# A change to a kernel

A Trainium2 kernel in raw Bass. Each change is traced through the code before it is run; then its result is given, and at the end why.

## The inputs

From the reference program:

~~~python
D_MODEL = 1024
BATCH = 1
SEQ = 512
DEPTH = 2
CHUNK = 64
EPS = 1e-6
PLE_DIM = 256
D_FF = 2816
FFN_RES = 0.5
N_EVEN = (DEPTH + 1) // 2
N_ODD = DEPTH // 2
GLA_HEADS = 4
GLA_V = D_MODEL // 2
GLA_DV = GLA_V // GLA_HEADS
GLA_QK = GLA_V // 2
GLA_DK = GLA_QK // GLA_HEADS
GLA_RANK = 16
GLA_GATE_TEMP = 16.0
LRU_WIDTH = D_MODEL // 2
LRU_BLOCKS = 8
LRU_BW = LRU_WIDTH // LRU_BLOCKS
CONV_W = 4
LRU_C = 8.0
MIX0_SPLITS = [int(c) for c in np.cumsum([GLA_QK, GLA_QK, GLA_V, GLA_V, GLA_RANK, LRU_WIDTH])]
MIX0_COLS = 2 * GLA_QK + 2 * GLA_V + GLA_RANK + 2 * LRU_WIDTH
MIX0_OUT = GLA_V + LRU_WIDTH
HG_DK = 128
HG_HEADS = D_MODEL // HG_DK
HG_DV = 128
HG_K = HG_HEADS * HG_DK
HG_V = HG_HEADS * HG_DV
MIX1_SPLITS = [HG_K, 2 * HG_K, 2 * HG_K + HG_V]
MIX1_COLS = 2 * HG_K + 2 * HG_V
MLA_HEADS = 8
QK_NOPE_DIM = 64
QK_ROPE_DIM = 32
V_HEAD_DIM = 64
Q_LORA_RANK = 256
KV_LORA_RANK = 128
QK_HEAD_DIM = QK_NOPE_DIM + QK_ROPE_DIM
D_ATTN = MLA_HEADS * V_HEAD_DIM
def setup_inputs(seed=0):
    out = dict(first_inputs(seed))
    for name, value in second_inputs(seed + 1).items():
        if name != "x":
            out[name + "_2"] = value
    return out
def setup_inputs(seed=0):
    import zlib
    import numpy as np
    out = dict(_drawn_inputs(seed))
    spreads = {}
    factors = {'ple_norm': 4.833,
     'gla_gate_bias': 3.187,
     'gla_head_norm': 2.734,
     'lru_conv_b': 2.976,
     'lru_ba': 8.0,
     'lru_bx': 8.0,
     'hgrn_lb_logits': 8.0,
     'hgrn_head_norm': 2.746,
     'norm2_w_2': 2.731,
     'b_ada_2': 3.376,
     'q_a_norm_w_2': 8.0,
     'kv_a_norm_w_2': 8.0,
     'q_nope_norm_w_2': 8.0,
     'q_pe_norm_w_2': 8.0,
     'k_nope_norm_w_2': 8.0,
     'k_pe_norm_w_2': 8.0,
     'conv_b_2': 8.0,
     'd_skip_2': 3.068,
     'ssd_norm_w_2': 4.032}
    for name, (base, spread) in spreads.items():
        noise = np.random.default_rng([zlib.crc32(name.encode()), seed]).standard_normal(out[name].shape)
        drawn = base * np.exp(spread * noise) if base else spread * noise
        out[name] = __import__('jax').numpy.asarray(drawn.astype(out[name].dtype))
    for name, factor in factors.items():
        out[name] = (out[name] * factor).astype(out[name].dtype)
    return out
~~~

## The kernel

This version passes the check below. Parts that the changes do not touch are left out, as marked.

~~~python
import numpy as np
from contextlib import ExitStack
import concourse.bass as bass
from concourse import mybir
F32 = mybir.dt.float32
F32R = mybir.dt.float32r
I32 = mybir.dt.int32
ALU = mybir.AluOpType
ACT = mybir.ActivationFunctionType
AX = mybir.AxisListType
MUL, ADD, SUB, MAX, MIN = ALU.mult, ALU.add, ALU.subtract, ALU.max, ALU.min
D, S, NF, FT, EPS = 1024, 512, 2816, 22, 1e-6
# ... lines 13 to 25 left out
        assert key in self.value, key
# ... lines 27 to 29 left out
    def then_inc(self, sig, key, by=1):
        sig.count(key, by)
        self.engine.prev = (sig, key)
        if self.inst is not None:
            self.inst.then_inc(sig.sem, by)
# ... lines 35 to 37 left out
    def wait_ge(self, sig, key):
        if self.e is None:
            return
        v = sig.value[key]
        if self.seen.get(sig.sem.name, 0) < v:
            self.seen[sig.sem.name] = v
            self.e.wait_ge(sig.sem, v)
    def own(self):
        if self.prev is not None:
            self.wait_ge(*self.prev)
# ... lines 48 to 62 left out
    def f(self, out, in_, func, **kw):
        return self.issue(lambda e: e.activation(out, in_, func, **kw))
class Vector(Engine):
    def tt(self, out, a, b, op):
        return self.issue(lambda e: e.tensor_tensor(out, a, b, op))
# ... lines 68 to 73 left out
    def copy(self, out, a):
        return self.issue(lambda e: e.tensor_copy(out, a))
    def recip(self, out, a):
        return self.issue(lambda e: e.reciprocal(out, a))
# ... lines 78 to 88 left out
class Tensor(Engine):
    def mm(self, out, l, r, start=True, stop=True):
        return self.issue(lambda e: e.matmul(out, l, r, start=start, stop=stop, skip_group_check=True))
    def tr(self, out, in_, ident):
        return self.issue(lambda e: e.transpose(out, in_, ident))
# ... lines 94 to 117 left out
def build(nc, I, out):
    with ExitStack() as ctx:
# ... lines 120 to 135 left out
        ch, _ = sb("ch", [128, 8, S], F32R, o_a)
        cl, _ = sb("cl", [128, 8, S], F32R, o_a + 8 * S * 4)
# ... lines 138 to 140 left out
        VT, _ = sb("VT", [128, 3 * 128])
        identr, _ = sb("ident", [128, 128], F32R)
        ident = identr[:, :].bitcast(F32)
# ... lines 144 to 148 left out
        R, _ = sb("R", [128, S])
# ... lines 150 to 156 left out
        G, _ = sb("G", [128, 8])
        small, _ = sb("small", [128, 160])
        assert off[0] <= nc.sbuf_top, (off[0], nc.sbuf_top)
        psum = [ctx.enter_context(nc.psum_tensor(f"ps{i}", [128, S], F32)) for i in range(8)]
        def A(i, n=1):
            return ar[:, i, :] if n == 1 else ar[:, i:i + n, :]
# ... lines 163 to 167 left out
        one = small[:, 55:56]
# ... lines 169 to 172 left out
        t8 = [small[:, 72 + 8 * i:80 + 8 * i] for i in range(6)]
# ... lines 174 to 177 left out
        tok4 = "p (b n) -> p b n"
# ... lines 179 to 186 left out
        formed = signal("pe_formed")
# ... lines 188 to 190 left out
        lo_part, x_new, summed, worked = signal("lo_part"), signal("x_new"), signal("summed"), signal("worked")
# ... lines 192 to 203 left out
        def wide(key, name, W, c0, n, first=0, k0=0, kt=8):
# ... lines 205 to 335 left out
        for name, key in (("q_nope", 'q_nope_norm_w_2'), ("k_nope", 'k_nope_norm_w_2')):
            vec(name, 2, n=2, pieces=[((0, 2, 0, 64), I[key]), ((0, 2, 64, 128), I[key])])
        for name, key in (("dt_bias", 'dt_bias_2'), ("a_log", 'a_log_2'), ("d_skip", 'd_skip_2')):
            vec(name, 2, n=2, pieces=[((0, 2, 32, 40), I[key])])
        def vectors(queue, tile):
            for i, (t, dst, src) in enumerate(vec_moves):
# ... lines 342 to 347 stand in the diff
            return VT[:, vec_at[name] + i:vec_at[name] + i + 1]
        def cols(name, i, n):
            return VT[:, vec_at[name] + i:vec_at[name] + i + n]
        xs_in = ar[:, 0:8, :].rearrange("p (b h) n -> p b (h n)", b=4)
# ... lines 352 to 357 left out
        class Banks:
            def __init__(self, pe):
                self.pe, self.turn, self.held, self.kept = pe, 0, set(), {}
            def take(self, key, hold=False, freed=None):
                while self.turn % 8 in self.held:
                    self.turn += 1
                b = self.turn % 8
                self.turn += 1
                bank_of[key] = b
                if b in self.kept:
                    self.pe.wait_ge(*self.kept[b])
                if freed is None:
                    emptied[b].expect(key)
                self.kept[b] = freed or (emptied[b], key)
                if hold:
                    self.held.add(b)
                return psum[b]
            def drop(self, key):
                self.held.discard(bank_of[key])
        def ps(key):
            return psum[bank_of.get(key, 0)]
        def left(key):
            return emptied[bank_of.get(key, 0)]
        def left_of(key):
            return (left(key), key)
        def pe_program(e):
# ... lines 384 to 386 left out
            def step(g):
                if g in ada_due:
# ... lines 389 to 391 left out
                    pe.tr(b[:, 0:128], adab[:, 0:128], ident[:, :])
                    pe.tr(b[:, 128:256], adab[:, 128:256], ident[:, :]).then_inc(formed, ("ada", i))
# ... lines 394 to 399 left out
            def operand(key, k):
                pe.wait_ge(hi_part, (*key, k))
                pe.wait_ge(lo_part, (*key, k))
            def freed(s, name):
# ... lines 404 to 407 left out
            def begin(s, names, ah, al, key, ks=range(8)):
                bs = []
                for k in ks:
                    for i, n in enumerate(names):
                        g = G_of[(s, *n)]
                        if i == len(bs):
                            step(g)
                            begun.add(g)
                            bs.append(banks.take((s, *n), True, freed(s, n)))
                        b = bs[i]
                        hi, lo = weights(g, k)
                        operand(key, k)
                        done = pe.three(b[:, :], hi[:, k, :], lo[:, k, :], ah[:, k, :], al[:, k, :], k == ks[0], k == ks[-1])
                        if k == ks[-1]:
                            done.then_inc(used, g)
# ... lines 423 to 479 left out
            def entered(s):
# ... lines 481 to 500 left out
                pe.mm(row[:, 0:424], one.to_broadcast([128, 128]), adab[:, 0:424]).then_inc(formed, (s, "row"))
# ... lines 502 to 504 left out
            def opened(s, names):
# ... lines 506 to 511 left out
                for k in range(8):
# ... lines 513 to 525 left out
                    if k == 3:
# ... lines 527 to 529 left out
                        pe.tr(b[:, 128:256], adab[:, 128:256], ident[:, :]).then_inc(formed, (s, "c"))
            def enter(s):
# ... lines 532 to 534 left out
                if s[0] in DEFERRED:
                    if s[0] == "ple":
                        praw = ar[:, 24:26, :].rearrange("p a n -> p (a n)").rearrange("p (b c) -> p b c", b=4)
                        pe.wait_ge(misc_in, (s, "in"))
                        for c in range(2):
# ... lines 540 to 542 left out
                            done.then_inc(formed, (s, "pt", c))
# ... lines 544 to 644 left out
            def mix0(s, nxt):
# ... lines 646 to 651 left out
                vt = A(22, 4)
# ... lines 653 to 827 left out
            def mix2(s, nxt):
# ... lines 829 to 832 left out
                vt = A(39, 4)
# ... lines 834 to 861 left out
                for sd in range(2):
# ... lines 863 to 865 left out
                    for k in range(4):
                        r = slice(128 * k, 128 * k + 128)
                        b = banks.take((s, "qu", sd, k))
                        for j in range(2):
                            operand((s, "a"), j)
                            pe.mm(b[:, 0:384], ch[:, j, r], lo[:, j, :], j == 0, False)
                            pe.mm(b[:, 0:384], cl[:, j, r], hi[:, j, :], False, False)
                            done = pe.mm(b[:, 0:384], ch[:, j, r], hi[:, j, :], False, j == 1)
# ... lines 874 to 881 left out
                for k in range(4):
                    done = pe.tr(b[0:96, 128 * k:128 * k + 128], Tt[:, k, 320:416], ident[:, :])
# ... lines 884 to 887 left out
                def PT(hd, k):
                    i = hd % 2
                    if k == 2:
                        return A(2)[:, 256 * i:256 * i + 256]
                    t = A((0, 9)[i] + (k > 0))
                    return t if k == 0 else t[:, 0:384] if k == 1 else t[:, 384:512]
                def QK(hd):
                    return (A(3), A(11)) if hd % 2 else (R[:, :], T1[1][:, :])
                def heads_turned(hd):
                    b = banks.take((s, "qt", hd))
                    pe.wait_ge(worked, (s, "qkn", hd // 4))
                    for k in range(4):
                        done = pe.tr(b[0:96, 128 * k:128 * k + 128], Qt[:, k, 96 * hd:96 * hd + 96], ident[:, :])
                    done.then_inc(formed, (s, "qt", hd))
                    if hd % 2 == 0:
                        b = banks.take((s, "kt", hd))
                        for k in range(4):
                            done = pe.tr(b[:, 128 * k:128 * k + 128], Kt[:, k, 64 * hd:64 * hd + 128], ident[:, :])
                        done.then_inc(formed, (s, "kt", hd))
                def scores(hd):
# ... lines 908 to 915 left out
                    pe.mm(b[:, :].rearrange(tok4, b=4)[:, 0:4:3, :], identr[:, :], above[:, :].unsqueeze(1).to_broadcast([128, 2, 128]),
# ... lines 917 to 923 left out
                def turn(hd):
                    b1 = None
                    pe.wait_ge(*left_of((s, "sc", hd, 1)))
                    for k in (0, 1, 3, 2):
                        b = b1 if k == 3 else banks.take((s, "pt", hd, k))
                        if k == 1:
                            b1 = b
                        o = (0, 0, 0, 384)[k]
                        for q in range(k, 4):
                            c = o + 128 * (q - k)
# ... lines 934 to 949 stand in the diff
                    xd = [sp[:, 4 + i, :] for i in range(4)]
                    W = [d.rearrange(tok4, b=4) for d in xd]
                    Bt = [sp[:, 8, :], sp[:, 9, :]]
                    PV = [None, sp[:, 10, :], sp[:, 11, :], sp[:, 12, :]]
# ... lines 954 to 957 left out
                    for a, src in enumerate((sq[1], ad)):
                        for k in range(4):
                            c = 32 * a + 8 * k
                            done = pe.tr(b[:, c:c + 8], src[32:40, 128 * k:128 * k + 128], ident[32:40, 32:40])
# ... lines 962 to 964 left out
                    pe.mm(b[:, 0:32], one.to_broadcast([128, 128]), sq[0][:, 0:32]).then_inc(formed, (s, "ends"))
                    def turned(t):
# ... lines 967 to 969 left out
                        for k in range(4):
                            done = pe.tr(b[:, 128 * k:128 * k + 128], src[:, 128 * k:128 * k + 128], ident[:, :])
# ... lines 972 to 979 left out
                    def weigh(t):
                        pe.wait_ge(hi_part, (s, "ad"))
                        pe.wait_ge(lo_part, (s, "ad"))
                        pe.wait_ge(worked, (s, "X3"))
                        for hd in (2 * t, 2 * t + 1):
                            b = banks.take((s, "w", hd))
                            pe.mm(b[:, :], X3[:, 64 * hd:64 * hd + 1].to_broadcast([128, 128]), parts, True, False)
                            pe.mm(b[:, :].rearrange(tok4, b=4), above[:, :], identr[:, :].unsqueeze(1).to_broadcast([128, 4, 128]),
# ... lines 988 to 1036 left out
                    for k in range(4):
                        done = pe.tr(b[:, 128 * k:128 * k + 128], E2[1][:, 128 * k:128 * k + 128], ident[:, :])
# ... lines 1039 to 1064 left out
                heads_turned(0)
                product(s, ("xb", 3), hh, hl, h)
                for hd in range(10):
                    if hd < 8:
                        scores(hd)
# ... lines 1070 to 1088 stand in the diff
                out_product(s, nxt, False)
            def constants():
                b = banks.take("vt12")
                pe.wait_ge(vec_in[1], "all")
                pe.wait_ge(vec_in[2], "all")
                pe.tr(b[:, 0:128], V[:, 0, :], ident[:, :])
                pe.tr(b[:, 128:256], V[:, 1, :], ident[:, :])
                pe.tr(b[:, 256:384], V[:, 2, :], ident[:, :]).then_inc(formed, "vt12")
# ... lines 1097 to 1106 left out
            bs = [banks.take(("xin", t), freed=arrived(t)) for t in range(8)]
            pe.wait_ge(curved, "ident")
            pe.wait_ge(pooled, "consts")
            for _ in range(4):
                pe.mm(bs[0][:, 0:128], ident[:, :], ones[:, :])
            for k in range(4):
                pe.wait_ge(x_in[k], "all")
                for t, b in enumerate(bs):
                    done = pe.tr(b[:, 128 * k:128 * k + 128], xs_in[:, k, 128 * t:128 * t + 128], ident[:, :])
# ... lines 1116 to 1120 left out
            pe.tr(b[:, 0:32], V[0:32, 0, :], ident[0:32, 0:32]).then_inc(formed, "vt0")
            b = banks.take("awake", freed=arrived(1))
            for _ in range(14):
                pe.mm(b[:, 0:128], ident[:, :], ones[:, :])
# ... lines 1125 to 1127 left out
            for i, s in enumerate(STAGES):
# ... lines 1129 to 1131 left out
        def act_program(e):
# ... lines 1133 to 1136 left out
            def step(g):
                while at[0] < len(mms) and at[0] <= g + 2:
# ... lines 1139 to 1144 left out
                    act.f(hi, src, ACT.Copy).then_inc(hi_split, i)
# ... lines 1146 to 1151 left out
            def begin(s, names):
                for n in names:
                    step(G_of[(s, *names[0])])
                    begun.add(G_of[(s, *n)])
# ... lines 1156 to 1172 left out
            def norm_tile(s, t):
# ... lines 1174 to 1178 left out
                act.f(hh[:, t, :], x[:, t, :], ACT.Copy, scale=col(name, i + t)).then_inc(hi_part, (s, "h", t))
            def gained(nxt, t):
# ... lines 1181 to 1185 left out
                act.f(hh[:, t, :], x[:, t, :], ACT.Copy, scale=G[:, t:t + 1]).then_inc(hi_part, (s, "h0", t))
# ... lines 1187 to 1220 left out
            def enter(s):
# ... lines 1222 to 1224 left out
                if s[0] in DEFERRED:
# ... lines 1226 to 1231 left out
                    if s[0] == "ple":
# ... lines 1233 to 1236 left out
                        for c in range(4):
                            r = slice(512 * c, 512 * c + 512)
                            act.f(wh4[:, r], wraw[:, r], ACT.Copy).then_inc(hi_part, (s, "pw", c))
                        for c in range(2):
                            act.wait_ge(formed, (s, "pt", c))
                            act.f(ch[:, c, :], ps((s, "pt", c))[:, :], ACT.Copy).then_inc(hi_part, (s, "p", c))
# ... lines 1243 to 1245 left out
                    act.f(R[:, :], ps(("al", s))[:, :], ACT.Copy).then_inc(left(("al", s)), ("al", s))
# ... lines 1247 to 1255 left out
                act.f(R[:, :], ps(("al", s))[:, :], ACT.Copy).then_inc(left(("al", s)), ("al", s))
            def output():
                bufs = [T1[0], T1[1], T3[0], T3[1], sq[0], sq[1], acc, R]
                for t in range(8):
# ... lines 1260 to 1263 left out
                    if t % 2:
                        act.wait_ge(formed, ("res", t))
                        act.f(bufs[t][:, :], ps(("res", t))[:, :], ACT.Copy).then_inc(left(("res", t)), ("res", t))
            shown = []
            def ffn(s, nxt):
                for j in range(11):
                    for a in range(2):
# ... lines 1271 to 1275 left out
                        elif j == 0:
                            act.wait_ge(*left_of((s, "w1", t)))
                            act.wait_ge(*left_of((s, "c")))
                            act.f(T1[a][:, :], T1[a][:, :], ACT.Silu, bias=t8[4][:, a:a + 1]).then_inc(curved, (s, "g", t))
# ... lines 1280 to 1283 left out
                    for a in range(2):
# ... lines 1285 to 1287 left out
                        act.f(uh[:, t, :], T3[a][:, :], ACT.Copy).then_inc(hi_part, (s, "u", t))
# ... lines 1289 to 1328 left out
            def final(s, nxt):
                entered(nxt)
                act.wait_ge(formed, ("al", s))
                act.f(R[:, :], ps(("al", s))[:, :], ACT.Copy).then_inc(left(("al", s)), ("al", s))
            def part(key, src, dst):
                act.f(dst, src, ACT.Copy).then_inc(hi_part, key)
            def mix0(s, nxt):
# ... lines 1336 to 1340 left out
                def decay():
# ... lines 1342 to 1361 left out
                    for t in range(2):
                        act.wait_ge(formed, (s, "kt", t))
                        act.f(kdt[:, :, 128 * t:128 * t + 128], ps((s, "kt", t))[:, :].rearrange("p (b n) -> p b n", b=4),
                              ACT.Copy).then_inc(left((s, "kt", t)), (s, "kt", t))
# ... lines 1366 to 1529 left out
            def mix2(s, nxt):
                l = s[1]
                Tt, Kt, vt = A(4, 4), A(34, 4), A(39, 4)
# ... lines 1533 to 1537 left out
                def convolved(t):
# ... lines 1539 to 1542 left out
                    act.f(T3[t % 2][:, :], ps((s, "xb", t))[:, :], ACT.Copy).then_inc(left((s, "xb", t)), (s, "xb", t))
                act.wait_ge(formed, (s, "row"))
                act.f(A(12)[:, 0:424], ps((s, "row"))[:, 0:424], ACT.Copy).then_inc(left((s, "row")), (s, "row"))
# ... lines 1546 to 1548 left out
                for c in (2, 0, 1):
                    act.wait_ge(formed, (s, "tt", c))
                    scale = col("q_a", 2 * l + c) if c < 2 else col("kv_a", l)
                    act.f(ch[:, c, :], ps((s, "tt", c))[:, :], ACT.Copy, scale=scale).then_inc(hi_part, (s, "a", c))
# ... lines 1553 to 1562 left out
                for k in range(4):
# ... lines 1564 to 1568 left out
                    act.f(vt[:, k, :], ps((s, "v", k))[:, :], ACT.Copy, scale=rv[:, k:k + 1]).then_inc(left((s, "v", k)), (s, "v", k))
# ... lines 1570 to 1582 left out
                def gate(t):
# ... lines 1584 to 1586 left out
                    act.f(A(24 + t), ps((s, "z", t))[:, :], ACT.Copy).then_inc(left((s, "z", t)), (s, "z", t))
                step(G_of[(s, "qu", 0)])
                for k in range(4):
# ... lines 1590 to 1593 left out
                    act.f(Qt[:, k, 0:384], ps((s, "qu", 0, k))[:, 0:384], ACT.Copy).then_inc(left((s, "qu", 0, k)), (s, "qu", 0, k))
# ... lines 1595 to 1604 left out
                act.f(T1[1][64:96, :], ps((s, "kpe"))[64:96, :], ACT.Copy).then_inc(curved, (s, "kpe"))
                act.f(A(11)[64:96, :], ps((s, "kpe"))[64:96, :], ACT.Copy).then_inc(left((s, "kpe")), (s, "kpe"))
# ... lines 1607 to 1609 left out
                def PT(hd, k):
                    i = hd % 2
                    return A(2)[:, 256 * i:256 * i + 256] if k == 2 else A((0, 9)[i] + (k > 0))
                def heads_turned(hd):
# ... lines 1614 to 1617 left out
                    act.f(T1[1][0:64, :], ps(key)[0:64, :], ACT.Copy, scale=kq[0:64, :]).then_inc(curved, key)
                    act.f(A(11)[0:64, :], ps(key)[64:128, :], ACT.Copy, scale=kq[64:128, :]).then_inc(left(key), key)
                def scores(hd):
                    m = t8[hd % 3]
                    for q in (0, 2, 3, 1):
                        act.wait_ge(worked, (s, "min", hd, q or 2))
# ... lines 1624 to 1630 stand in the diff
                        if q:
                            key = (s, "sc", hd, 0 if q == 2 else q)
                            e.then_inc(left(key), key)
                        else:
                            e.then_inc(curved, (s, "sc", hd, 0))
                def turn(hd):
                    for k in (0, 2):
# ... lines 1638 to 1644 stand in the diff
                    al = als[:, 0:32].rearrange("p (b h) -> p b h", b=4)
                    cd = als[:, 32:64].rearrange("p (b h) -> p b h", b=4)
                    de = als[:, 64:96].rearrange("p (b h) -> p b h", b=4)
                    nacs = T1[0][:, 32:64].rearrange("p (b h) -> p b h", b=4)
# ... lines 1649 to 1651 left out
                    def turned(t):
                        act.wait_ge(formed, (s, "xt", t))
                        act.f(Bt[t - 4], ps((s, "xt", t))[:, :], ACT.Copy).then_inc(left((s, "xt", t)), (s, "xt", t))
                    def weigh(t):
                        for hd in (2 * t, 2 * t + 1):
# ... lines 1657 to 1659 left out
                            W = xd[hd % 4].rearrange(tok4, b=4)
# ... lines 1661 to 1678 left out
                    act.f(hl[:, 6, :], A(43), ACT.Copy).then_inc(hi_part, (s, "ad"))
# ... lines 1680 to 1717 left out
                convolved(3)
                for hd in range(10):
                    if hd < 8:
                        scores(hd)
# ... lines 1722 to 1727 stand in the diff
                while next(ssd, 0):
                    pass
# ... lines 1730 to 1737 stand in the diff
                begin(s, [("out", 0), ("out", 1)])
                out_product(s, nxt, True)
            def constants():
                act.wait_ge(left("vt12"), "vt12")
                act.f(c_act, cols("c", 0, 8), ACT.Silu).then_inc(curved, "c_act")
                yield from apart()
                a0, a1, a2 = (t8[i][:, 0:4] for i in range(3))
# ... lines 1745 to 1751 left out
                act.f(t8[1], t8[1], ACT.Exp).then_inc(curved, "lb0")
                act.f(t8[2], t8[2], ACT.Exp).then_inc(curved, "lb1")
# ... lines 1754 to 1756 left out
                act.f(lnlb, t8[5], ACT.Ln).then_inc(curved, "lnlb")
# ... lines 1758 to 1768 left out
            act.wait_ge(pooled, "ident")
            act.f(identr[:, :], ident0, ACT.Copy).then_inc(curved, "ident")
# ... lines 1771 to 1773 left out
            act.f(above[:, :], above0, ACT.Copy).then_inc(curved, "above")
            def copied(t):
                act.wait_ge(formed, ("xin", t))
                act.f(x[:, t, :], ps(("xin", t))[:, :], ACT.Copy).then_inc(curved, ("xin", t))
            def split(g, half):
                hi, _, src, key = slices(g, half)
                act.wait_ge(*((raw_in[0], 0) if half else (first_in, "all")))
                act.f(hi, src, ACT.Copy).then_inc(hi_split, key)
# ... lines 1782 to 1803 left out
            for i, s in enumerate(STAGES):
# ... lines 1805 to 1807 left out
        def dve_program(e):
# ... lines 1809 to 1866 left out
            def begin(s, names):
                for n in names:
                    step(G_of[(s, *names[0])])
                    begun.add(G_of[(s, *n)])
# ... lines 1871 to 1890 left out
            def norm_tile(s, t):
# ... lines 1892 to 1894 left out
                dve.stt(hl[:, t, :], x[:, t, :], col(name, i + t), hh[:, t, :].bitcast(F32), MUL, SUB).then_inc(lo_part, (s, "h", t))
            def gained(nxt, t):
                s = normed_by(nxt)
                dve.wait_ge(hi_part, (s, "h0", t))
                dve.stt(hl[:, t, :], x[:, t, :], G[:, t:t + 1], hh[:, t, :].bitcast(F32), MUL, SUB).then_inc(lo_part, (s, "h0", t))
# ... lines 1900 to 1911 left out
            def modulated(s, sh, r, key=None):
                bufs = [T1[0], T1[1], T3[0], T3[1]]
                at_sh = 48 * s[1] + 8 * sh
                def low(t):
                    dve.wait_ge(hi_part, (s, "h", t))
                    dve.stt(hl[:, t, :], bufs[t % 4][:, :], mod[:, at_sh + t:at_sh + t + 1], hh[:, t, :].bitcast(F32), ADD,
                            SUB).then_inc(lo_part, (s, "h", t))
                for t in range(8):
                    if t > 3:
                        dve.wait_ge(lo_part, (s, "h", t - 4))
# ... lines 1922 to 1940 left out
            def token_roots(s):
                dve.wait_ge(formed, ("tm", s))
                if s[0] in DEFERRED:
                    dve.rsum(tk, ps(("tm", s))[:, :].rearrange(tok4, b=4)).then_inc(left(("tm", s)), ("tm", s))
                else:
                    dve.copy(tk, ps(("tm", s))[:, 0:4]).then_inc(left(("tm", s)), ("tm", s))
            def enter(s):
# ... lines 1948 to 1950 left out
                if s[0] in DEFERRED:
                    begin(s, names[:2])
                    if s[0] == "ple":
# ... lines 1954 to 1956 left out
                        for c in range(4):
                            r = slice(512 * c, 512 * c + 512)
                            dve.wait_ge(hi_part, (s, "pw", c))
                            dve.tt(wl4[:, r], wraw[:, r], wh4[:, r].bitcast(F32), SUB).then_inc(lo_part, (s, "pw", c))
                        for c in range(2):
                            dve.wait_ge(hi_part, (s, "p", c))
                            dve.tt(cl[:, c, :], ps((s, "pt", c))[:, :], ch[:, c, :].bitcast(F32), SUB).then_inc(lo_part, (s, "p", c))
# ... lines 1964 to 1979 left out
                dve.rsum(t8[4][:, 0:2], ps((s, "c"))[:, 0:256].rearrange("p (a n) -> p a n", a=2)).then_inc(left((s, "c")), (s, "c"))
# ... lines 1981 to 1984 left out
            def output():
                bufs = [T1[0], T1[1], T3[0], T3[1], sq[0], sq[1], acc, R]
                for t in range(8):
# ... lines 1988 to 1991 left out
                    if t % 2 == 0:
                        dve.wait_ge(formed, ("res", t))
                        dve.copy(bufs[t][:, :], ps(("res", t))[:, :]).then_inc(left(("res", t)), ("res", t))
# ... lines 1995 to 2124 left out
            def part(key, src, hi, lo):
                dve.wait_ge(hi_part, key)
                return dve.tt(lo, src, hi.bitcast(F32), SUB)
# ... lines 2128 to 2141 left out
            def mix0(s, nxt):
# ... lines 2143 to 2145 left out
                vt = A(22, 4)
# ... lines 2147 to 2305 left out
            def mix1(s, nxt):
# ... lines 2307 to 2351 left out
                for t in range(8):
# ... lines 2353 to 2358 left out
                    for i in TURNED[t]:
                        k = (s, "kt", i)
                        dve.wait_ge(formed, k)
                        dve.copy(kdt[:, :, 128 * i:128 * i + 128], ps(k)[:, :].rearrange("p (b n) -> p b n", b=4)).then_inc(left(k), k)
                stt_buf = [[A(40), A(41)], [A(42), T3[0][:, :]]]
                def states(j):
                    for c in (2 * j, 2 * j + 1):
                        new, old = stt_buf[c % 2], stt_buf[(c + 1) % 2]
                        for q in range(2):
                            k = (s, "st", c, q)
                            dve.wait_ge(formed, k)
                            if c == 0:
                                dve.copy(new[q], ps(k)[:, :]).then_inc(left(k), k)
# ... lines 2372 to 2380 left out
                def frames(j):
                    for q in range(2):
                        c = slice(8 * j + 4 * q, 8 * j + 4 * q + 4)
                        dve.wait_ge(squared, (s, "o", j, q))
                        dve.rsum(sm[:, c], T1[q][:, :].rearrange(tok4, b=4)).then_inc(worked, (s, "osum", j, q))
# ... lines 2386 to 2388 left out
                def scaled(j):
                    for q in range(2):
# ... lines 2391 to 2393 left out
                        dve.tt(A(24 + 2 * j + q).rearrange(tok4, b=4), ps(k)[:, :].rearrange(tok4, b=4), r, MUL).then_inc(left(k), k)
                def turn(*heads):
# ... lines 2396 to 2400 left out
                    for hd in heads:
                        part((s, "c", hd), A(16 + hd), ch[:, hd, :], cl[:, hd, :]).then_inc(lo_part, (s, "c", hd))
# ... lines 2403 to 2427 left out
            def mix2(s, nxt):
# ... lines 2429 to 2460 left out
                for c in (2, 0, 1):
                    scale = col("q_a", 2 * l + c) if c < 2 else col("kv_a", l)
                    dve.wait_ge(hi_part, (s, "a", c))
                    dve.stt(cl[:, c, :], ps((s, "tt", c))[:, :], scale, ch[:, c, :].bitcast(F32), MUL, SUB).then_inc(lo_part, (s, "a", c))
# ... lines 2465 to 2478 left out
                for k in range(4):
                    dve.wait_ge(formed, (s, "kn", k))
                    dve.copy(Kt[:, k, :], ps((s, "kn", k))[:, :]).then_inc(left((s, "kn", k)), (s, "kn", k))
# ... lines 2482 to 2501 left out
                def normed(sd):
                    c = slice(48 * sd, 48 * sd + 48)
                    dve.wait_ge(curved, (s, "root", sd))
                    dve.recip(rs[:, c], ss[:, c]).then_inc(worked, (s, "rs", sd))
                    pe = by_head(Qt, 96, sd)[:, :, :, 64:96]
                    t2 = A(14, 2).rearrange("p a n -> p (a n)").rearrange("p (b h n) -> p b h n", b=4, n=32)[:, :, 4 * sd:4 * sd + 4, :]
                    CW, SW = (A(38)[:, a:a + 128].rearrange(tok4, b=4).unsqueeze(2).to_broadcast([128, 4, 4, 32]) for a in (256, 384))
                    dve.own()
                    dve.tt(pe, pe, stats(rs, sd, 2).unsqueeze(3).to_broadcast([128, 4, 4, 32]), MUL).then_inc(worked, (s, "qpn", sd))
# ... lines 2511 to 2519 left out
                def normed_nope(sd):
                    q, kn = by_head(Qt, 96, sd)[:, :, :, 0:64], by_head(Kt, 64, sd)
                    dve.wait_ge(worked, (s, "rs", sd))
                    dve.tt(q, q, stats(rs, sd, 1).unsqueeze(3).to_broadcast([128, 4, 4, 64]), MUL).then_inc(worked, (s, "qn", sd))
                    dve.tt(kn, kn, stats(rs, sd, 0).unsqueeze(3).to_broadcast([128, 4, 4, 64]), MUL).then_inc(worked, (s, "qkn", sd))
# ... lines 2525 to 2531 left out
                for k in range(4):
# ... lines 2533 to 2536 left out
                    dve.copy(Qt[:, k, 384:768], ps((s, "qu", 1, k))[:, 0:384]).then_inc(left((s, "qu", 1, k)), (s, "qu", 1, k))
# ... lines 2538 to 2546 left out
                def PT(hd, k):
                    return A((0, 9)[hd % 2] + 1)
                def heads_turned(hd):
# ... lines 2550 to 2553 left out
                    dve.copy(Q[0:96, :], ps((s, "qt", hd))[0:96, :]).then_inc(left((s, "qt", hd)), (s, "qt", hd))
                def scores(hd):
                    m = t8[hd % 3]
# ... lines 2557 to 2559 left out
                        dve.wait_ge(formed, (s, "sc", hd, q or 2))
                        if hd > 2:
                            dve.wait_ge(*left_of((s, "sc", hd - 3, 1)))
                        dve.rmin(m[:, q:q + 1], b[:, o:o + 128 * q + 128]).then_inc(worked, (s, "min", hd, q))
                def turn(hd):
# ... lines 2565 to 2582 stand in the diff
                    cd = als[:, 32:64].rearrange("p (b h) -> p b h", b=4)
                    de = als[:, 64:96].rearrange("p (b h) -> p b h", b=4)
                    xt = sp[:, 0:4, :]
                    xd = [sp[:, 4 + i, :] for i in range(4)]
                    xd4 = sp[:, 4:8, :]
# ... lines 2588 to 2590 left out
                    def turned(t):
# ... lines 2592 to 2594 left out
                        dve.tt(o, ps(k)[:, :].rearrange("p (b h n) -> p b h n", b=4, h=2),
                               TKt[:, 0, :, 2 * t:2 * t + 2].unsqueeze(3).to_broadcast([128, 4, 2, 64]), MUL).then_inc(left(k), k)
                    def decayed(t):
# ... lines 2598 to 2601 left out
                        dve.tt(xd4[:, :, c].rearrange(heads4, h=2), xt[:, :, c].rearrange(heads4, h=2),
                               de[:, :, 2 * t:2 * t + 2].unsqueeze(3).to_broadcast([128, 4, 2, 64]), MUL).then_inc(worked, (s, "xd", t))
                    def state(c):
                        k = (s, "sn", c)
                        if c == 0:
                            dve.wait_ge(formed, k)
                            dve.copy(PV[1], ps(k)[:, :]).then_inc(left(k), k)
# ... lines 2609 to 2611 left out
                        dve.tt(PV[c + 1].rearrange("p (h n) -> p h n", h=8), PV[c].rearrange("p (h n) -> p h n", h=8),
                               cd[:, c, :].unsqueeze(2).to_broadcast([128, 8, 64]), MUL).then_inc(worked, (s, "pv", c))
# ... lines 2614 to 2621 left out
                    def frames(t):
# ... lines 2623 to 2625 left out
                        dve.tt(E[:, 128:S], E[:, 128:S], ps((s, "y2", t))[:, 128:S], MUL).then_inc(left((s, "y2", t)), (s, "y2", t))
# ... lines 2627 to 2630 left out
                        dve.tt(y[:, 128:S], y[:, 128:S], E[:, 128:S], ADD).then_inc(worked, (s, "y0", t))
# ... lines 2632 to 2635 left out
                    dve.copy(T1[0][:, 0:64], ps((s, "dtk"))[:, 0:64]).then_inc(left((s, "dtk")), (s, "dtk"))
                    dve.wait_ge(formed, (s, "ends"))
                    dve.copy(al, ps((s, "ends"))[:, 0:32].rearrange("p (h b) -> p b h", b=4)).then_inc(left((s, "ends")), (s, "ends"))
# ... lines 2639 to 2647 left out
                    for g in range(2):
                        k = (s, "gm", g)
                        dve.wait_ge(formed, k)
                        dve.copy(Gm[g], ps(k)[:, :]).then_inc(left(k), k)
                    decayed(3)
                    dve.wait_ge(hi_part, (s, "ad"))
                    dve.tt(hl[64:72, 6, :], ad[32:40, :], hl[32:40, 6, :].bitcast(F32), SUB).then_inc(lo_part, (s, "ad"))
# ... lines 2655 to 2676 left out
                    dve.rsum(sm[:, 0:4], ps(k)[:, :].rearrange(tok4, b=4)).then_inc(left(k), k)
# ... lines 2678 to 2702 left out
                def between():
# ... lines 2704 to 2713 left out
                    if i == 4:
# ... lines 2715 to 2718 left out
                        dve.tt(cm[:, 0:32].rearrange("p (h b) -> p h b", b=4),
                               ad.rearrange(tok4, b=4)[:, :, 127].unsqueeze(1).to_broadcast([128, 8, 4]),
                               ident[:, 32:40].unsqueeze(2).to_broadcast([128, 8, 4]), MUL).then_inc(worked, (s, "ends"))
# ... lines 2722 to 2731 left out
                for hd in range(10):
                    if hd < 8:
                        scores(hd)
                    if hd < 7:
                        heads_turned(hd + 1)
                    between()
# ... lines 2738 to 2756 stand in the diff
            def constants():
                dve.wait_ge(formed, "vt12")
                dve.copy(VT[:, 32:384], ps("vt12")[:, 32:384]).then_inc(left("vt12"), "vt12")
                yield from apart()
                dve.own()
                dve.wait_ge(curved, "lam2")
                dve.stt(t8[3][:, 0:4], cols("lru_lambda", 0, 4), 0.0, t8[2][:, 0:4], MIN, SUB).then_inc(worked, "lam3")
                dve.own()
                dve.ts(clam, t8[3][:, 0:4], 8.0, MUL).then_inc(worked, "clam")
# ... lines 2766 to 2768 left out
                dve.tt(t8[0], l0, l1, MAX).then_inc(worked, "lb max")
                dve.own()
                dve.tt(t8[1], l0, t8[0], SUB).then_inc(worked, "lb in0")
                dve.tt(t8[2], l1, t8[0], SUB).then_inc(worked, "lb in")
                yield from apart()
                dve.wait_ge(curved, "lb1")
                dve.tt(t8[3], t8[1], t8[2], ADD).then_inc(worked, "lb sum")
                dve.own()
                dve.recip(t8[4], t8[3]).then_inc(worked, "lb rec")
                dve.own()
                dve.tt(t8[1], t8[1], t8[4], MUL).then_inc(worked, "lb p0")
                dve.tt(t8[2], t8[2], t8[4], MUL).then_inc(worked, "lb p1")
                dve.own()
                dve.tt(t8[3], t8[1], t8[2], ADD).then_inc(worked, "lb c")
                dve.own()
                dve.tt(t8[5], t8[3], t8[1], SUB).then_inc(worked, "lb")
                dve.own()
                dve.ts(onelb, t8[5], -1.0, MUL, s2=1.0, op1=ADD).then_inc(worked, "onelb")
# ... lines 2787 to 2793 left out
                dve.copy(dskip, ps("skip")[:, 0:8]).then_inc(left("skip"), "skip")
# ... lines 2795 to 2801 left out
                dve.copy(pos, A(41)[:, 4:8].bitcast(I32)).then_inc(worked, "a0")
                dve.own()
                dve.tt(angle, pos.unsqueeze(2).to_broadcast([128, 4, 16]), rowv[:, 0:16].unsqueeze(1).to_broadcast([128, 4, 16]),
# ... lines 2805 to 2809 left out
                for i, cc in enumerate((c1, c2, c3)):
# ... lines 2811 to 2818 left out
            def copied(t):
                dve.wait_ge(formed, ("xin", t))
                dve.copy(x[:, t, :], ps(("xin", t))[:, :]).then_inc(x_new, (None, t))
# ... lines 2822 to 2829 left out
            dve.copy(VT[:, 0:32], ps("vt0")[:, 0:32]).then_inc(left("vt0"), "vt0")
# ... lines 2831 to 2852 left out
        def pool_program(e):
# ... lines 2854 to 2962 left out
            for w, src in rows:
                pool.dma(rowv[:, at:at + w], src.to_broadcast([128, w])).then_inc(misc_in, ("row", at), 16)
# ... lines 2965 to 3029 left out
~~~

## The check

Each version is built for the chip and then run in the instruction-level simulator with its race detector on. The run must end, and the outputs must be finite and agree with the reference within bounds. A version can fail by a data race, a semaphore race, a deadlock, NaN or inf, wrong values, a read of memory that it has not written, or a refusal by the build. The simulator fills memory that was never written with NaN and refuses most reads of bytes that still belong to an earlier tile. The race detector takes semaphore waits and drains, with what follows from them, as order. Queue order serves between TensorE's matmuls and transposes, except in the row-tile case below; on another engine it does not order a compute instruction's write after an earlier compute instruction's read, whatever the distance. It also counts as data races, when nothing orders them, two engines on one PSUM bank and 32-partition quadrant, reads included; two matmuls from different row tiles of one tiling mode into one bank and quadrant; and two Pool instructions in which different Q7 cores both read or both write the same 16 partitions, the cores being counted from each operand's start partition. A wait on an engine's compute instruction covers its earlier compute instructions. Most reads of SBUF or PSUM bytes last written under another tensor's name are refused, padding included.

## Change 1, to the kernel above

~~~diff
--- before.py
+++ after.py
@@ -342,6 +342,8 @@
                 if t == tile:
                     last = i == 0 or all(m[0] != tile for m in vec_moves[i + 1:]) and tile != 1
                     queue.dma(dst, src).then_inc(vec_in[0 if i == 0 else 1 if tile == 0 else 2], "all" if last else ("part", i), 16)
+        def shares_of(j):
+            return small[:, 136 + 8 * (j % 2):144 + 8 * (j % 2)].rearrange("p (q h) -> p q h", h=2)
         def arrived(t):
             return (curved, ("xin", t)) if t % 2 else (x_new, (None, t))
         def col(name, i=0):
@@ -934,16 +936,23 @@
                             done = pe.tr(b[:, c:c + 128], P(hd, q)[:, 128 * k:128 * k + 128], ident[:, :])
                         if k != 1:
                             done.then_inc(formed, (s, "pt", hd, k))
-                def values(hd):
-                    b = banks.take((s, "val", hd))
+                def values(j):
+                    heads = (2 * j, 2 * j + 1)
+                    b = banks.take((s, "val", j))
                     pe.wait_ge(*left_of((s, "v", 3)))
-                    for k in (0, 1, 2):
-                        pe.wait_ge(*left_of((s, "pt", hd, k)))
+                    for hd in heads:
+                        for k in (0, 1, 2):
+                            pe.wait_ge(*left_of((s, "pt", hd, k)))
+                    for k in range(4):
+                        for h, hd in enumerate(heads):
+                            done = pe.mm(b[64 * h:64 * h + 64, 128 * k:S], vt[:, k, 64 * hd:64 * hd + 64], PT(hd, k)[:, 0:S - 128 * k],
+                                         k == 0, k == 3)
+                    done.then_inc(formed, (s, "val", j))
+                    b = banks.take((s, "share", j))
+                    pe.wait_ge(worked, (s, "share", 2 * j + 1))
                     for q in range(4):
-                        for k in range(q + 1):
-                            done = pe.mm(b[:, 64 * q:64 * q + 64], PT(hd, k)[:, 128 * (q - k):128 * (q - k) + 128],
-                                         vt[:, k, 64 * hd:64 * hd + 64], k == 0, k == q)
-                    done.then_inc(formed, (s, "val", hd))
+                        done = pe.tr(b[:, 128 * q:128 * q + 128], shares_of(j)[:, q, :].unsqueeze(2).to_broadcast([128, 2, 64]), ident[:, :])
+                    done.then_inc(formed, (s, "share", j))
                 def states():
                     ad = A(43)
                     xt = sp[:, 0:4, :]
@@ -1070,19 +1079,13 @@
                     if hd < 7:
                         heads_turned(hd + 1)
                     between()
+                    if hd > 2 and hd % 2:
+                        values((hd - 3) // 2)
                     if 0 < hd < 9:
                         turn(hd - 1)
                     between()
-                    if hd > 1:
-                        values(hd - 2)
                 while next(ssd, 0):
                     pass
-                for j in range(4):
-                    b = banks.take((s, "cat", j), freed=(lo_part, (s, "c", j)))
-                    pe.wait_ge(*left_of((s, "val", 7)))
-                    for q in range(4):
-                        done = pe.tr(b[:, 128 * q:128 * q + 128], A(12 + q)[:, 128 * j:128 * j + 128], ident[:, :])
-                    done.then_inc(formed, (s, "cat", j))
                 pe.wait_ge(pooled, (s, "v8", 1))
                 along((s, "al", 1), sm[:, 4:8])
                 begin(s, [("out", 0), ("out", 1)], ch, cl, (s, "c"), (0, 4, 1, 5, 2, 3, 6, 7))
@@ -1624,7 +1627,7 @@
                         if hd > 1:
                             act.wait_ge(formed, (s, "pt", hd - 2, 2))
                         if hd > 2:
-                            act.wait_ge(*left_of((s, "val", hd - 3)))
+                            act.wait_ge(worked, (s, "share", hd - 3))
                         b = ps((s, "sc", hd, 0 if q == 2 else q))
                         o = 128 if q == 2 else 0
                         e = act.f(P(hd, q), b[:, o:o + 128 * q + 128], ACT.Exp, bias=m[:, q:q + 1], scale=-1.0, accum_out=m[:, 4 + q:5 + q])
@@ -1638,7 +1641,7 @@
                         key = (s, "pt", hd, k)
                         act.wait_ge(formed, key)
                         if hd > 1:
-                            act.wait_ge(formed, (s, "val", hd - 2))
+                            act.wait_ge(formed, (s, "val", hd // 2 - 1))
                         act.f(PT(hd, k), ps(key)[:, 0:512 - 128 * k], ACT.Copy).then_inc(left(key), key)
                 def states():
                     als = T1[0][:, 64:160]
@@ -1722,6 +1725,10 @@
                     if hd < 7:
                         heads_turned(hd + 1)
                     between()
+                    if hd > 2 and hd % 2:
+                        key = (s, "share", (hd - 3) // 2)
+                        act.wait_ge(formed, key)
+                        act.f(A(12 + (hd - 3) // 2), ps(key)[:, :], ACT.Copy).then_inc(left(key), key)
                     if 0 < hd < 9:
                         turn(hd - 1)
                     between()
@@ -1730,8 +1737,9 @@
                 for k in (0, 4, 1, 5, 2, 3, 6, 7):
                     j = k % 4
                     if k < 4:
-                        act.wait_ge(formed, (s, "cat", j))
-                        part((s, "c", j), ps((s, "cat", j))[:, :], ch[:, j, :])
+                        act.wait_ge(*left_of((s, "val", j)))
+                        act.wait_ge(formed, (s, "val", 3))
+                        part((s, "c", j), A(12 + j), ch[:, j, :])
                     else:
                         act.wait_ge(*(left_of((s, "al", j // 2)) if j % 2 else (worked, (s, "yn", j))))
                         part((s, "c", k), A(16 + j), ch[:, k, :])
@@ -2565,18 +2573,18 @@
                     m = t8[hd % 3]
                     key = (s, "pt", hd, 1)
                     dve.wait_ge(*left_of((s, "sc", hd, 1)))
-                    dve.recip(m[:, 4:8], m[:, 4:8]).then_inc(worked, (s, "share", hd))
+                    if hd > 3:
+                        dve.wait_ge(formed, (s, "share", hd // 2 - 2))
+                    dve.recip(shares_of(hd // 2)[:, :, hd % 2], m[:, 4:8]).then_inc(worked, (s, "share", hd))
                     dve.wait_ge(formed, (s, "pt", hd, 3))
                     if hd > 1:
-                        dve.wait_ge(formed, (s, "val", hd - 2))
+                        dve.wait_ge(formed, (s, "val", hd // 2 - 1))
                     dve.copy(PT(hd, 1), ps(key)[:, :]).then_inc(left(key), key)
-                def values(hd):
-                    m = t8[hd % 3]
-                    key = (s, "val", hd)
+                def values(j):
+                    key = (s, "val", j)
                     dve.wait_ge(formed, key)
-                    dve.wait_ge(worked, (s, "share", hd))
-                    dve.tt(A(12, 4)[:, :, 64 * hd:64 * hd + 64], ps(key)[:, 0:256].rearrange(tok4, b=4),
-                           m[:, 4:8].unsqueeze(2).to_broadcast([128, 4, 64]), MUL).then_inc(left(key), key)
+                    dve.wait_ge(*left_of((s, "share", j)))
+                    dve.tt(A(12 + j), ps(key)[:, :], A(12 + j), MUL).then_inc(left(key), key)
                 def states():
                     als = T1[0][:, 64:160]
                     al = als[:, 0:32].rearrange("p (b h) -> p b h", b=4)
@@ -2738,19 +2746,18 @@
                     if 0 < hd < 9:
                         turn(hd - 1)
                     between()
-                    if hd > 1:
-                        values(hd - 2)
+                    if hd > 2 and hd % 2:
+                        values((hd - 3) // 2)
                 while next(ssd, 0):
                     pass
                 for k in (0, 4, 1, 5, 2, 3, 6, 7):
                     j = k % 4
                     if k < 4:
-                        dve.wait_ge(formed, (s, "cat", j))
-                        part((s, "c", j), ps((s, "cat", j))[:, :], ch[:, j, :], cl[:, j, :]).then_inc(lo_part, (s, "c", j))
+                        dve.wait_ge(formed, (s, "val", 3))
+                        part((s, "c", j), A(12 + j), ch[:, j, :], cl[:, j, :]).then_inc(lo_part, (s, "c", j))
                     else:
                         if j > 1:
                             scaled(j)
-                        dve.wait_ge(formed, (s, "cat", 3))
                         part((s, "c", k), A(16 + j), ch[:, k, :], cl[:, k, :]).then_inc(lo_part, (s, "c", k))
                 begin(s, [("out", 0), ("out", 1)])
                 out_product(s, nxt, lambda t: mod[:, 48 * l + 16 + t:48 * l + 17 + t], True)
~~~

### Trace

1. The hunks in diff order.
- Shared: `shares_of(j)` is a view of `small[:, 136+8*(j%2) : 144+8*(j%2)]`, shaped [128,4,2].
- PE `values(j)`: two heads per call. Values now come out transposed in one bank, and a second bank "share" holds four transposes of a broadcast share.
- PE loop: `values` moves ahead of `turn`, on odd hd from 3 to 9. The "cat" block (4 banks, transposes of A(12..15)) goes.
- ACT `scores`: waits on `worked (share, hd-3)` instead of the emptied val bank.
- ACT `turn`: waits on val `hd//2-1`.
- ACT loop: copies the share bank to A(12+j).
- ACT tail: splits A(12+j) into `ch[:, j]`.
- DVE `turn`: reciprocal into `shares_of`.
- DVE `values(j)`: product in place in A(12+j).
- DVE tail: the low part comes from A(12+j), and both "cat" waits go, including `(s, "cat", 3)` before the parts k >= 4.

2. Is the transposed product right? For k=0 the matmul writes columns 0:512 with start; k=1 writes 128:512, k=2 256:512, and k=3 384:512 with stop. PT(hd,k) holds query blocks q=k..3 at 128*(q-k), so `[:, 0:S-128k]` lands on columns 128k:S. Head h fills partitions 64h..64h+63. Per the Trainium skill's PSUM page, the first matmul clears bits only in the quadrants it writes. Heads 0 and 1 use quadrants 0-1 and 2-3, so their interleaving is harmless. PT widths are 512, 384, 256 and 128, and all match.

3. Are the shares laid out to match? `recip(shares_of(hd//2)[:, :, hd % 2], m[:, 4:8])` writes [128,4]. The view `[:, q, :]` broadcast to [128,2,64] transposes to partition 64h+d, column 128q+token. That is the layout of the val bank, and the result is the transposed concatenation that "cat" used to make. `ch[:, j]` needs features 128j..128j+127, which are heads 2j and 2j+1. The values are right. Whether the transpose builder takes a three-dimensional `in_` is not printed. Neither are the other owners of `small[:, 136:152]`.

4. Slot reuse of the shares. DVE turn(4) writes slot 0 after `formed (share, 0)`, turn(5) the same, and turn(6) and turn(7) wait on share 1. These cover the PE reads of the same slot. `m[:, 4:8]` is rewritten by ACT scores(hd) after `worked share hd-3`, which covers the reciprocal's read. Closed.

5. PT reuse. Heads 2 and 3 wait on val 0, 4 and 5 on val 1, 6 and 7 on val 2. PE issues values(0) at hd=3 before turn(2), values(1) at hd=5 before turn(4), and values(3) at hd=9. The wait on pt (hd,1) comes from the DVE copy, which also covers k=3. No circular wait here.

6. Can the bank rotation lock? At hd=3 PE takes val 0, share 0 and three pt banks, then runs the second `between()`. DVE empties val 0 only after its own second `between()`. With nothing held, three more takes fit before the val bank comes round. The body of `between` is left out, so a lock is possible but not shown.

7. A(12+j) from writer to first readers. ACT copies share j there and increments left(share j). DVE waits `left_of((s, "share", j))`, multiplies in place, and increments left(val j). In the tail ACT waits `left_of((s, "val", j))`, reads A(12+j), and increments hi_part (c,j). DVE then waits hi_part (c,j) in `part`, which reaches back to its own product through ACT. Read after write is closed.

8. What else lies on A(12..15)? `ch` is placed at `o_a` and `cl` at `o_a + 8 * S * 4`... in bytes per partition this is eight rows of S fp32. The definition of `o_a` is left out, but three printed facts fit `ar` starting there:
- PT lives in A(0), A(1), A(2), A(9) and A(10), and the new code waits for `formed val 3` before writing `ch[:, j]` and `cl[:, j]`, though nothing in those parts reads PSUM val 3.
- The removed DVE line `dve.wait_ge(formed, (s, "cat", 3))` stood before every write of `cl[:, 4..7]`, while ACT had no such wait for `ch[:, 4..7]`.
- The cat transposes read A(12..15), which under this placement are exactly `cl[:, 4..7]`.
So `cl[:, 4+j]` is A(12+j).

9. Is the write of `cl[:, 4]` ordered after the reads of A(12)? The order is (0, 4, 1, 5, 2, 3, 6, 7).
- DVE k=0: `wait hi_part (c,0)`, then `tt(cl[:,0], A(12), ch[:,0])`, increment lo_part (c,0).
- DVE k=4: `wait hi_part (c,4)`, then `tt(cl[:,4], A(16), ch[:,4])`, which writes A(12).
ACT's read of A(12) is covered, because hi_part (c,4) follows it on ACT. DVE's own read at k=0 is another matter. The printed `part` is only `dve.wait_ge(hi_part, key)` and the subtract; there is no `own()` and no wait on lo_part (c,0).

10. Could hi_part (c,4) carry the order through ACT? ACT k=4 waits `(worked, (s, "yn", 0))`. DVE's tail calls `scaled(j)` only for j > 1, so yn 0 belongs to work before the tail and precedes the k=0 read. ACT's k=0 part precedes it as well. Nothing ACT waits for between them shows DVE's k=0 part finished. The check says queue order on this engine does not order a write after an earlier read. The code's habit agrees: `modulated` waits on its own `lo_part (s,"h",t-4)` explicitly.

11. The later pairs. k=5 writes A(13) straight after k=1 read it; ACT k=5 waits left (al,0), which gives no evidence of DVE's k=1 part. For k=6, ACT appears to wait for yn 2, which DVE's `scaled(2)` would give after the k=2 and k=3 reads, so that pair looks ordered. The exposed pairs are k=0/k=4 and k=1/k=5. In the old code the k=0 part read the PSUM "cat" bank, so the conflict did not exist; cat 3 protected PE's reads of A(12..15). Moving the read to A(12+j) on DVE made a new write-after-read that no line closes.

12. Weighing. The arithmetic, share slots and PT reuse hold. Bank rotation and the `small` columns rest on lines left out, and whether the builder takes the transpose operand is not printed. The firmest fault is DVE writing `cl[:, 4]` over A(12) after its own unordered read, and again at `cl[:, 5]` over A(13), on every schedule if the placement inferred in step 8 holds. The forecast is a data race in the mix2 tail.

Verdict before the run: it fails with a data race (chance of passing: 17 in 100).

### Result

The version was refused by the build.

~~~text
AssertionError: matmul: the stationary operand (lhsT) lowers to [[160, 128], [1, 2], [0, 64]], which must be a [K, M] pattern with exactly one free dimension (got 3 dims including the partition dim); slice or rearrange lhsT so its free dims merge (the compiler back end: "RHS AP can only have one free dimension")
  line 954, in values: done = pe.tr(b[:, 128 * q:128 * q + 128], shares_of(j)[:, q, :].unsqueeze(2).to_broadcast([128, 2, 64]), ident[:, :])
  line 93, in tr: return self.issue(lambda e: e.transpose(out, in_, ident))
  line 49, in issue: return Issued(self, None if self.e is None else fn(self.e))
  line 93, in <lambda>: return self.issue(lambda e: e.transpose(out, in_, ident))
~~~

## Trying a fix

The message refuses the stationary operand of `pe.tr` in `values`. `shares_of(j)` is [128, 4, 2]; `[:, q, :]` leaves two heads, and the broadcast to [128, 2, 64] gives [160, 128], the partition step and count, then [1, 2] and [0, 64]. Step 1 over two heads and step 0 over 64 cannot merge, while a stationary operand takes one free dimension. Change 1 added this line. A repair needs one head per transpose: a [128, 1] share broadcast to 64 columns, written to partitions 64h to 64h+63. This keeps the layout without a wider share buffer. The printed stationary operands elsewhere have one free dimension. Steps 9 to 11 also expose, likely, `cl[:, 4]` and `cl[:, 5]` written over A(12) and A(13) after unordered reads; the removed cat wait needs a successor, `lo_part`.

~~~diff
--- before.py
+++ after.py
@@ -952,5 +952,6 @@
                     pe.wait_ge(worked, (s, "share", 2 * j + 1))
                     for q in range(4):
-                        done = pe.tr(b[:, 128 * q:128 * q + 128], shares_of(j)[:, q, :].unsqueeze(2).to_broadcast([128, 2, 64]), ident[:, :])
+                        for h in range(2):
+                            done = pe.tr(b[64 * h:64 * h + 64, 128 * q:128 * q + 128], shares_of(j)[:, q, h:h + 1].to_broadcast([128, 64]), ident[:, :])
                     done.then_inc(formed, (s, "share", j))
                 def states():
@@ -2759,4 +2760,5 @@
                         if j > 1:
                             scaled(j)
+                        dve.wait_ge(lo_part, (s, "c", j))
                         part((s, "c", k), A(16 + j), ch[:, k, :], cl[:, k, :]).then_inc(lo_part, (s, "c", k))
                 begin(s, [("out", 0), ("out", 1)])
~~~

Each transpose now has a [128, 64] operand with one free dimension, and eight of them fill the share bank in the same layout. The last one still signals after all. The `lo_part` wait names an instruction already issued, so it cannot lock, and it orders each overwrite after the read. Left open are a transpose output starting at partition 64, the other owners of `small[:, 136:152]`, and the bank rotation around `between`. These leave the odds moderately good. Chance of passing: 66 in 100.

The patched version was refused by the build.

~~~text
DOES NOT COMPILE: (Matmult: I-11454)Source Kernel "kernel:"File "kernel.py",line 93 [INTERNAL_ERROR] [NCC_IBIR151] PSUM partition on transpose matrix multiplication outputs must be 0, got partition 64 instead!
[cut]
~~~

### A second try, on top of the first

The operand refusal is gone; the first patch fell short because its own write to partition 64 breaks another rule. The trace under the message is cut, but its head names line 93, the `e.transpose` in `tr`, and says that a transpose's PSUM output must start at partition 0 and got 64. That 64 is `64 * h` for h = 1 in the patched line; every printed transpose of the kernel starts at 0. A repair must keep one free dimension and still reach partitions 64 to 127. A plain matmul does: with the broadcast share as stationary operand and `ident` as moving one, row 64h+d, column token is the sum over partitions of share times identity, which is the token's share. The matmul of `values` into `b[64 * h:64 * h + 64, ...]` already writes those partitions. No other printed transpose has the slip.

~~~diff
--- before.py
+++ after.py
@@ -953,5 +953,5 @@
                     for q in range(4):
                         for h in range(2):
-                            done = pe.tr(b[64 * h:64 * h + 64, 128 * q:128 * q + 128], shares_of(j)[:, q, h:h + 1].to_broadcast([128, 64]), ident[:, :])
+                            done = pe.mm(b[64 * h:64 * h + 64, 128 * q:128 * q + 128], shares_of(j)[:, q, h:h + 1].to_broadcast([128, 64]), ident[:, :])
                     done.then_inc(formed, (s, "share", j))
                 def states():
~~~

The message's rule names transposes, and `pe.mm` issues a plain matmul with start and stop set. Its eight outputs use disjoint columns or quadrants and nothing accumulates, so clearing the written bits harms none. The shares are finite, so the identity's zeros add nothing. Rounding of the float32 product is a small new risk. The columns of `small` and the bank rotation remain unprinted, as before, and a hidden second fault there weighs most. Chance of passing: 74 in 100.

The patched version passed the check.

The run confirms that plain matmuls build the share bank and that the patched version passes; it was not run on a chip. The patch cures the refusal and gives up only the transpose form. "A repair needs one head per transpose" is false: that form was refused, and one head per plain matmul passed. The added `lo_part` wait was tested by no run alone and rests likely on left-out `o_a`; for j of 2 and 3 it is likely more order than needed.

## Why change 1 failed

Two rules decide the case, and both come from the build's messages. A stationary operand has exactly one free dimension, and a transpose's PSUM output starts at partition 0. Change 1 was refused by the first rule, and the first patch by the second. A plain float32 matmul, as here, has to keep only the first. Before the change, the cat transposes kept both: each read 128 dense columns of `A(12 + q)` and wrote all partitions of `b` from 0.

On a chip. The build refuses this version, so no program exists and nothing reaches a chip.

The trace in hindsight. Step 3 reached the refused line, wrote that "Whether the transpose builder takes a three-dimensional `in_` is not printed", and left it. It never wrote out the lowered pattern, though `small`, `shares_of` and the `to_broadcast` on that line give every number. Printed stationary operands such as `one.to_broadcast([128, 128])` and `X3[:, 64 * hd:64 * hd + 1].to_broadcast([128, 128])` keep one free dimension. The broadcasts with two free dimensions, `above[:, :].unsqueeze(1).to_broadcast([128, 2, 128])` among them, stand on the moving side. That contrast was a warning, not proof.

Step 12 put a possible race ahead of this question, although a build refusal is met before any race. Its forecast of a data race, and the verdict that repeats it, were false: the version was refused by the build.

The race of steps 9 to 11 was not run in the failing version. The patched version adds `dve.wait_ge(lo_part, (s, "c", j))` before the parts k >= 4. Its pass agrees with the trace's reading but does not prove that the race would have been reported.

The run of the patched version met no lock of the bank rotation, which step 6 left open, and no fault in the columns of `small`, which step 3 left open.

To carry over. When a view becomes the stationary operand of a matmul, or the input of a TensorE transpose, which is its stationary operand, write out its [step, count] pairs: the free ones must merge into one dimension, and a step of 1 over two elements followed by a step of 0 over 64 does not. If the transpose is then split, check that each PSUM output still starts at partition 0; a plain float32 matmul with the identity, as here, may start at 64.
